# A change to a kernel

A Trainium2 kernel in raw Bass. Each change is traced through the code before it is run; then its result is given, and at the end why.

## The inputs

From the reference program:

~~~python
D_MODEL = 1024
BATCH = 1
SEQ = 256
DEPTH = 2
CHUNK = 64
Q_BLOCK = 128
ROPE_THETA = 500000.0
NORM_EPS = 1e-6
N_MIXERS = 2
DA_HEADS = 8
DA_HEAD_DIM = D_MODEL // (2 * DA_HEADS)
DA_ROT = DA_HEAD_DIM // 4
MLA_HEADS = 16
MLA_Q_RANK = 384
MLA_KV_RANK = 256
MLA_NOPE = 64
MLA_ROPE = 32
MLA_V = 64
FFN_HIDDEN = 2816
CONV_WIDTH = 3
N_DA_LAYERS = (DEPTH + N_MIXERS - 1) // N_MIXERS
N_MLA_LAYERS = DEPTH // N_MIXERS
N_CONV_LAYERS = (DEPTH + N_MIXERS - 1) // N_MIXERS
N_ATTN_LAYERS = DEPTH // N_MIXERS
N_HEADS = 16
N_KV_HEADS = 4
HEAD_DIM = D_MODEL // N_HEADS
GROUP = N_HEADS // N_KV_HEADS
WINDOW = 128
BLOCK = 128
NEG_INF = -1e30
N_BUCKETS = 32
MAX_DISTANCE = 128
PEER_HEADS = 8
N_KEYS = 128
N_EXPERTS = N_KEYS * N_KEYS
PEER_TOPK = 16
QUERY_DIM = 256
SUB_DIM = QUERY_DIM // 2
PEER_CHUNK = 128
RMS_EPS = 1e-6
_drawn_inputs = setup_inputs
def setup_inputs(seed=0):
    out = dict(first_inputs(seed))
    for name, value in second_inputs(seed + 1).items():
        if name != "x":
            out[name + "_2"] = value
    return out
def setup_inputs(seed=0):
    import zlib
    import numpy as np
    out = dict(_drawn_inputs(seed))
    spreads = {}
    factors = {'attn_norm_g': 2.85,
     'ffn_norm_g': 4.421,
     'da_subln_g': 4.836,
     'mla_q_norm_g': 8.0,
     'mla_kv_norm_g': 8.0,
     'ffn_conv_b': 4.578,
     'final_norm_g': 4.127,
     'attn_norm_g_2': 8.0,
     'attn_sink_2': 8.0,
     'rel_bias_2': 8.0,
     'ffn_norm_g_2': 8.0,
     'peer_w_q_2': 3.814,
     'peer_subkeys_2': 3.816,
     'peer_u_2': 4.225,
     'peer_v_2': 3.794,
     'final_norm_g_2': 2.879}
    for name, (base, spread) in spreads.items():
        noise = np.random.default_rng([zlib.crc32(name.encode()), seed]).standard_normal(out[name].shape)
        drawn = base * np.exp(spread * noise) if base else spread * noise
        out[name] = __import__('jax').numpy.asarray(drawn.astype(out[name].dtype))
    for name, factor in factors.items():
        out[name] = (out[name] * factor).astype(out[name].dtype)
    return out
~~~

## The kernel

This version passes the check below. Parts that the changes do not touch are left out, as marked.

~~~python
from contextlib import ExitStack
import numpy as np
import concourse.bass as bass
from concourse import mybir
ALU = mybir.AluOpType
ACT = mybir.ActivationFunctionType
AX = mybir.AxisListType
F32 = mybir.dt.float32
F32R = mybir.dt.float32r
U32 = mybir.dt.uint32
P = 128
T = 256
# ... lines 13 to 80 left out
LEAD = 38
# ... lines 82 to 87 left out
def program(nc, I, consts, hot, laid_columns, laid_rows, out):
    plan = {}
    at = [0, 0]
    def linear(name, blocks, groups):
        plan[name] = (at[0], at[1])
# ... lines 93 to 99 left out
    linear("mla_in", 6, 2)
# ... lines 101 to 111 left out
    linear("gqa_qkv", 12, 3)
# ... lines 113 to 121 left out
    for b in range(2):
        sizes[plan["mla_in"][0] + 4 + b] = 4 * 160
# ... lines 124 to 132 left out
    def v_block(layer, i):
        B = plan[f"peer{layer}"][0] + LEAD
        if i < LEAD - 1:
            return B + i
        return B + 2 * i - LEAD + 2 - (1 if i == P - 1 else 0)
    with ExitStack() as ctx:
# ... lines 139 to 161 left out
        Ah = sb("Ah", [P, 2, T], F32R)
        Al = sb("Al", [P, 2, T], F32R)
# ... lines 164 to 168 left out
        gl = sb("gl", [P, 2, T])
        kept = sb("kept", [P, KEPT - IN_X - 20, T])
        Af = kept[:, 0:2, :]
# ... lines 172 to 196 left out
        def lead_row(layer, j):
# ... lines 198 to 206 left out
            return gl[:, j % 2, :]
# ... lines 208 to 210 left out
        def S(name):
            if name not in sems:
                sems[name] = ctx.enter_context(nc.semaphore(name))
            return sems[name]
        raw_in = [S(f"raw_in{i}") for i in range(RING)]
        hi_made, lo_made, split_used = S("hi_made"), S("lo_made"), S("split_used")
# ... lines 217 to 261 left out
        da.S, da.PT = view(12288, 16, 384), view(18432, 4, 384)
# ... lines 263 to 279 left out
        mla.S, mla.PT = view(17728, 16, 384), view(23872, 8, 384)
# ... lines 281 to 298 left out
        gqa.S, gqa.PT = view(7168, 16, 512), view(23552, 4, 512)
# ... lines 300 to 340 left out
        G = view(0, P, T)
# ... lines 342 to 348 left out
        for name, kcs in (("n0", 8), ("oda", 8), ("n1", 8), ("n2", 8), ("mcq", 3), ("mck", 2), ("omla", 8), ("n3", 8),
# ... lines 350 to 353 left out
        for i, (name, adds, j) in enumerate((("n0", 0, 0), ("n1", 4, 0), ("n2", 8, 1), ("n3", 12, 1), ("f0", 16, 2), ("n4", 20, 2),
                                             ("n5", 24, 3), ("n6", 28, 4), ("n7", 32, 4), ("f1", 36, 5))):
            norms[name] = (i, adds, j)
        halves = {name: 2 * n for n, name in enumerate(("n1", "n2", "n3", "n5", "n6", "n7", "f1"))}
        BEHIND = ("n0", "n2", "n6")
# ... lines 359 to 361 left out
        tcopies = {"da_qkv": 0, "mla_in": 6, "mla_uq": 8, "mla_ukv": 11, "gqa_qkv": 15}
# ... lines 363 to 370 left out
        def _(pe):
# ... lines 372 to 410 left out
            def rows_group(B, G0, per, ncol, k0=0, ex=0, behind=None):
                pair = 2 * (G0 % 2)
                kc, last = k0, k0 + sum(per) - 1
                for b, m in enumerate(per):
                    pe.wait_ge(lo_made, made(B + b) + ex)
# ... lines 416 to 423 left out
                    i.then_inc(split_used, 1)
# ... lines 425 to 427 left out
            def cols_group(B, G0, ex=0):
                pair = 2 * (G0 % 2)
                for b in range(4):
                    pe.wait_ge(lo_made, made(B + b) + ex)
# ... lines 432 to 437 left out
                    i.then_inc(split_used, 1)
                fresh[0] = None
            def paired_group(B, G0, ex=0):
                pair = 2 * (G0 % 2)
                for b in range(4):
                    pe.wait_ge(lo_made, made(B + b) + ex)
# ... lines 444 to 450 left out
                    i.then_inc(split_used, 1)
                fresh[0] = None
            def wide(name, ah, al, kcs, within={}):
# ... lines 454 to 473 left out
                for kc in range(kcs - 2):
# ... lines 475 to 479 left out
                    i.then_inc(split_used, 1)
                if name in ("down0", "down1"):
                    pe.wait_ge(S("act_lo"), 11 * (int(name[-1]) + 1))
                for t in range(TT):
                    for h in range(2):
                        for kc in (kcs - 2, kcs - 1):
# ... lines 486 to 489 left out
                            if t and h:
                                i.then_inc(split_used, 1)
# ... lines 492 to 530 left out
            def attention(a, groups):
# ... lines 532 to 582 left out
                        i = pe.matmul(PS[:, b, t * T:(t + 1) * T], anti,
                                      gqkv[:, t, (GQA_H + GQA_KV) * GQA_DH:(GQA_H + 2 * GQA_KV) * GQA_DH], start=True, stop=True)
                    i.then_inc(aux_full, 1)
                def pairs(s):
                    for j in new_pairs(a, s) if s < a.nsub else ():
                        pair(j)
                def step(s, paired=False):
                    if not paired:
                        pairs(s)
                    if s < a.nsub:
                        scores(s)
                    if 0 <= s - 5 < a.nsub:
                        turn_weights(s - 5)
                    if s == 7:
                        for g in groups:
                            acc_ready(g)
                        if a is gqa:
                            pe.wait_ge(S("v_turned"), 1)
                        if a is da:
                            pe.wait_ge(S("copied_act"), 6)
                            pe.wait_ge(S("copied_dve"), 6)
                    if s >= 7:
                        values(s - 7)
                    elif paired:
                        pairs(s + 1)
                    if a is not da and s >= a.nsub + 5:
                        turn_heads(a, (0,) if s == a.nsub + 5 else (1, 2), bank)
                def rest(first, paired=False):
                    for s in range(first, a.nsub + 7):
                        step(s, paired and s == first)
                    ao = S(f"{nm}_o_read")
                    acc_free[groups[-1]] = acc_free[groups[-1] - 1] = [(ao, 2 * DA_H if a is da else 4)]
                    bank_free[4] = [(ao, 2 * DA_H if a is da else 5)]
                return step, rest, pairs, turn_v
            def peer(layer):
                B, G0 = plan[f"peer{layer}"]
                a0 = layer * P
                h_summed, a_made = S("h_summed"), S("a_made")
                h0 = (P - LEAD) * layer - LEAD
                def hidden(i, ex=0, exa=0):
                    n = u_block(layer, i)
                    pe.wait_ge(lo_made, made(n) + ex)
                    if i >= LEAD + 2:
                        pe.wait_ge(h_summed, h0 + i - 1 + exa)
                    elif layer:
                        pe.wait_ge(h_summed, P - LEAD)
                    s = n % RING
                    both = PS[:, 6 + i % 2, :].rearrange("p (c t) -> p c t", c=2)
                    for k in range(KD):
                        if i == LEAD and k % 2 == 0:
                            pe.wait_ge(S("x_low"), 4 * layer + k // 2 + 1)
                        pe.matmul(both, hi[:, s, k * P:(k + 1) * P], xx[:, :, k, :], start=k == 0, stop=False)
                    for k in range(KD):
                        m = pe.matmul(both[:, 0, :], lo[:, s, k * P:(k + 1) * P], xh[:, k, :], start=False, stop=k == KD - 1)
                    m.then_inc(split_used, 1)
                def values(i, ex=0, exa=0):
                    n = v_block(layer, i)
                    pe.wait_ge(lo_made, made(n) + ex)
                    pe.wait_ge(a_made, a0 + i + 1 + exa)
                    s = n % RING
                    for t in range(TT):
                        for h in range(2):
                            ts = slice(t * P, (t + 1) * P)
                            w = slice(h * 512, (h + 1) * 512)
                            m = mm3(PS[:, 2 * ((G0 + h) % 2) + t, :], Ah[:, i % 2, ts], Al[:, i % 2, ts],
                                    hi[:, s, w], lo[:, s, w], i == 0, i == P - 1)
                            if i == P - 1 and not (t and h):
                                m.then_inc(part_summed, 1)
                    m.then_inc(split_used, 1)
                pe.wait_ge(S("lead_gelu"), LEAD * (layer + 1) - 1)
                for i in range(4):
                    values(i)
                for b in range(4, 8):
                    for s, v in bank_free[b]:
                        pe.wait_ge(s, v)
                with pe.Fori(0, (LEAD - 6) // 4, 1) as it:
                    for i in range(4, 8):
                        values(i, it * 4, it * 4)
                values(LEAD - 2)
                for i in (LEAD, LEAD + 1):
                    hidden(i)
                    values(i - 1)
                with pe.Fori(0, (P - LEAD - 2) // 4, 1) as it:
                    for i in range(LEAD + 2, LEAD + 6):
                        hidden(i, it * 8, it * 4)
                        values(i - 1, it * 8, it * 4)
                values(P - 1)
                for h in range(2):
                    acc_free[G0 + h] = [(x_new, xadds[f"peer{layer}"] + 3 + h)]
            def routing(layer):
                wq = f"wq{layer}"
                B, G0 = plan[wq]
                ra, rd = S("rq_act"), S("rq_dve")
                def scores(j):
                    pe.wait_ge(ra, 4 * layer + j + 1)
# ... lines 678 to 694 left out
                def lead(j):
# ... lines 696 to 711 left out
                    if j < THREE:
# ... lines 713 to 720 left out
                        m.then_inc(split_used, 1)
# ... lines 722 to 730 left out
                    m.then_inc(split_used, 1)
# ... lines 732 to 825 left out
            norm("n2")
            rows_linear("mla_in", [([2] * 4, 512, 0), ([4, 4], 160, 0)])
# ... lines 828 to 851 left out
            for layer in range(2):
                if layer:
                    norm("n6")
                    B, G1 = plan["gqa_qkv"]
                    G0 = plan["gqa_wo"][1]
                    step, rest, pairs, turn_v = attention(gqa, (G0, G0 + 1))
                    for g in range(3):
# ... lines 859 to 861 left out
                        acc_free[G1 + g] = [(s, tcopies["gqa_qkv"] + g + 1) for s in tcopy]
# ... lines 863 to 873 left out
        def _(act):
            cp = nc.scalar
            def split(B, size=BLK, ex=0):
                s = B % RING
                act.wait_ge(raw_in[s], landed[B] + 4 * ex)
                if B >= RING:
                    act.wait_ge(split_used, B - RING + 1 + ex)
                cp.activation(hi[:, s, 0:size], raw[:, s, 0:size], ACT.Copy).then_inc(hi_made, 1)
            nxt = [0]
            def splits_to(B):
                while nxt[0] < B:
                    split(nxt[0], sizes.get(nxt[0], BLK))
                    nxt[0] += 1
            def turned(name, gain, first=0, ks=None):
                base, kcs = xt[name]
                for k in range(kcs) if ks is None else ks:
                    if k % 2 == 0:
                        act.wait_ge(aux_full, aux_at[(name, k // 2)])
                        b = aux_bank[(name, k // 2)]
                    sc = 1.0 if gain is None else (pT[:, gain + k:gain + k + 1] if isinstance(gain, int) else gain)
                    cp.activation(xh[:, first + k, :], PS[:, b, (k % 2) * T:(k % 2 + 1) * T], ACT.Copy,
                                  scale=sc).then_inc(xt_hi, 1)
            def norm(name, gain=None):
                i, adds, j = norms[name]
                def scale(t):
                    act.wait_ge(S("rstd_made"), 2 * i + t + 1)
                    cp.activation(XS[:, t, 512:D], X[:, t, 512:D], ACT.Copy, scale=rstd[:, t:t + 1]).then_inc(xs_made, 1)
                def root(t):
                    act.wait_ge(S("half_summed"), halves[name] + t + 1)
                    act.wait_ge(sq_made, 4 * i + 2 * t + 2)
                    cp.activation(ss[:, 6 + t:7 + t], ss[:, 2 * t + 1:2 * t + 2], ACT.Sqrt, bias=eps_half[:, t:t + 1]).then_inc(rt_made, 1)
                whole = name not in ("f0", "f1") + BEHIND
                if not adds:
                    act.wait_ge(S("set_up"), 1)
                cp.activation(small[:, 58:59], ss[:, 4:5], ACT.Sqrt)
                for q, (t, w) in enumerate(quarters):
                    if adds:
                        act.wait_ge(x_new, adds - 3 + q)
                    elif q % 2 == 0:
                        act.wait_ge(S(f"x_in{t}"), 16)
                    cp.activation(XS[:, t, w], X[:, t, w], ACT.Square, scale=0.5 * D ** -0.5,
                                  accum_out=ss[:, q:q + 1]).then_inc(sq_made, 1)
                    if q == (2 if name in ("n6", "f1") else 1):
                        root(0)
                    if q == 2 and whole:
# ... lines 919 to 924 stand in the diff
                if whole:
                    scale(1)
                if gain is not None:
                    turned(name, gain)
            def two_norms(gain):
                i = norms["f0"][0]
                def root_both(t):
                    act.wait_ge(ms_made, 2 * i + 2 * t + 2)
                    cp.activation(rt2[:, t:t + 1], ms2[:, t:t + 1], ACT.Sqrt).then_inc(rt_made, 1)
                def scale(t):
                    act.wait_ge(S("rstd_made"), 2 * i + t + 1)
                    cp.activation(XS[:, t, 512:D], XS[:, t, 512:D], ACT.Copy, scale=rs2[:, t:t + 1]).then_inc(xs_made, 1)
                cp.activation(small[:, 58:59], ss[:, 4:5], ACT.Sqrt)
                for q, (t, w) in enumerate(quarters):
                    act.wait_ge(x_new, norms["f0"][1] - 3 + q)
                    cp.activation(junk[:, t, w], X[:, t, w], ACT.Square, scale=0.5 * D ** -0.5,
                                  accum_out=ss[:, q:q + 1]).then_inc(sq_made, 1)
                    act.wait_ge(S("y_made"), q + 1)
                    cp.activation(junk2[:, t, w], XS[:, t, w], ACT.Square, scale=0.5 * D ** -0.5,
                                  accum_out=sy[:, q:q + 1]).then_inc(sq_made, 1)
                    if q == 1:
                        root_both(0)
                scale(0)
                root_both(1)
                scale(1)
                turned("n4", gain)
                for t in range(TT):
                    cp.activation(ss[:, 6 + t:7 + t], ss[:, 4 + t:5 + t], ACT.Sqrt).then_inc(rt_made, 1)
            def rows_copy(name, g, G0, size, dst, bank_ex=0, ex=0):
                cp.copy(dst(0), PS[:, 2 * (G0 % 2), 0:size]).then_inc(S("copied_act"), 1)
            def attention(a):
                nm = a.name
                w_all = P * len(a.blocks)
# ... lines 958 to 1029 left out
            def after(B):
                act.wait_ge(split_used, B)
# ... lines 1032 to 1055 left out
            def qkv_copy(g, it=0):
                ex = it * 2
                act.wait_ge(split_used, B + 4 * g + 4 + ex * 4)
# ... lines 1059 to 1087 left out
            def ffn(layer, nm, gain):
# ... lines 1089 to 1092 left out
                def conv_a(g, it=0):
                    act.wait_ge(split_used, B + 4 * g + 4 + it * 8)
# ... lines 1095 to 1131 left out
            norm("n2", G_ATTN + KD)
            def rows_linear(name, groups, dst, after=(), normed=None):
# ... lines 1134 to 1140 left out
                def copy(g):
                    act.wait_ge(split_used, ends[g])
# ... lines 1143 to 1156 left out
            copies = tcopies["mla_in"]
# ... lines 1158 to 1168 left out
            rows_linear("mla_in", [([2] * 4, 512, 0), ([4, 4], 160, 0)],
                        lambda t, g: proj[:, t, 0:512] if g == 0 else proj[:, t, 512:672], {0: q_part}, "n2")
# ... lines 1171 to 1179 left out
            for g in range(4):
                act.wait_ge(split_used, B + g + 1)
# ... lines 1182 to 1190 left out
            for g in range(6):
                if g < 5:
                    splits_to(B + 4 * g + 8)
                if g < 2:
                    act.wait_ge(split_used, B + 4 * g + 4)
# ... lines 1196 to 1209 left out
            def routing(layer):
# ... lines 1211 to 1218 left out
                def u_high(j):
                    n = u_block(layer, j)
                    act.wait_ge(raw_in[n % RING], landed[n])
                    if j >= 4:
                        act.wait_ge(split_used, u_block(layer, j - 4) + 1)
                    cp.activation(lead_hi(j), raw[:, n % RING, :], ACT.Copy).then_inc(S("u_high"), 1)
                splits_to(B + 4)
                for g in range(4):
# ... lines 1227 to 1231 left out
                    act.wait_ge(split_used, B + 4 * g + 4)
# ... lines 1233 to 1237 left out
                def lead(j):
                    act.wait_ge(split_used, u_block(layer, j) + 1)
# ... lines 1240 to 1258 left out
                def batch(b):
                    act.wait_ge(aux_full, n0 + b + 1)
                    src = PS[:, 4 + (n0 + b) % 4, :].rearrange("p (t i) -> p t i", t=4)
                    dst = G[:, :, 4 * b:4 * b + 4].rearrange("p i t -> p t i")
# ... lines 1263 to 1281 left out
            def peer(layer, lead):
                B, _ = plan[f"peer{layer}"]
                a0 = layer * P
                M = B + LEAD
                h0 = LEAD * layer
                def gelu(i, exa=0):
                    act.wait_ge(S("h_summed"), (P - LEAD) * layer + i - LEAD + 1 + exa)
                    cp.activation(gl[:, i % 2, :], gl[:, i % 2, :], ACT.Gelu).then_inc(S("gelu_made"), 1)
                def lead_high(i, ex=0):
                    act.wait_ge(S("lead_weighed"), h0 + i + 1 + ex)
                    if i >= 2:
                        act.wait_ge(split_used, v_block(layer, i - 2) + 1 + ex)
                    g = G[:, bass.ds(i + ex, 1), :].rearrange("p a b -> p (a b)")
                    cp.activation(Ah[:, i % 2, :], g, ACT.Copy).then_inc(S("lead_high"), 1)
# ... lines 1296 to 1331 left out
            B, G0 = plan["gqa_qkv"]
            def group_copy(g):
                act.wait_ge(split_used, B + 4 * g + 4)
# ... lines 1335 to 1357 left out
        def _(dve):
# ... lines 1359 to 1370 left out
            def split(B, size=BLK, ex=0):
                s = B % RING
                dve.wait_ge(hi_made, made(B) + ex)
                V.tensor_tensor(lo[:, s, 0:size], raw[:, s, 0:size], hi[:, s, 0:size].bitcast(F32),
                                ALU.subtract).then_inc(lo_made, 1)
# ... lines 1376 to 1384 left out
            def exp_small(x, n, ni, r, p):
                link(V.tensor_scalar(x, x, -87.0, 88.0, ALU.max, ALU.min))
                link(V.tensor_scalar(n, x, 1.0 / float(np.log(2.0)), 12582912.0, ALU.mult, ALU.add))
                link(V.tensor_scalar(n, n, 12582912.0, None, ALU.subtract))
# ... lines 1389 to 1402 left out
            def splits_to(B):
                while nxt[0] < B:
                    split(nxt[0], sizes.get(nxt[0], BLK))
                    nxt[0] += 1
            def turned(name, gain, first=0, ks=None):
                base, kcs = xt[name]
                for k in range(kcs) if ks is None else ks:
# ... lines 1410 to 1413 left out
                    if gain is None:
                        i = V.tensor_tensor(xl[:, first + k, :], src, xhk, ALU.subtract)
                    else:
                        g = pT[:, gain + k:gain + k + 1] if isinstance(gain, int) else gain
                        i = V.scalar_tensor_tensor(xl[:, first + k, :], src, g, xhk, ALU.mult, ALU.subtract)
# ... lines 1419 to 1428 left out
                                    ALU.add).then_inc(ms_made, 1)
            def half_sum(name, t):
                dve.wait_ge(sq_made, 4 * norms[name][0] + 2 * t + 1)
                V.tensor_scalar(eps_half[:, t:t + 1], ss[:, 2 * t:2 * t + 1], EPS / 4, None, ALU.add).then_inc(S("half_summed"), 1)
            def root(name, t):
                i, adds, j = norms[name]
                dve.wait_ge(ms_made, 2 * i + t + 1)
                dve.wait_ge(rt_made, 2 * i + t + 1)
                rsqrt_one(ss[:, 4 + t:5 + t], ss[:, 6 + t:7 + t], rstd[:, t:t + 1], rstd[:, 2 + t:3 + t]).then_inc(S("rstd_made"), 1)
            def scaled(name, t):
                i, adds, j = norms[name]
                dve.wait_ge(S("rstd_made"), 2 * i + t + 1)
                if name == "f1":
                    dve.wait_ge(S("gain_in"), 32)
                    for w in ((slice(0, 512), slice(512, D)) if t else (slice(0, D),)):
                        V.scalar_tensor_tensor(XS[:, t, w], X[:, t, w], rstd[:, t:t + 1], fing[:, w], ALU.mult,
                                               ALU.mult).then_inc(S("final_made"), 1)
                else:
                    V.tensor_scalar(XS[:, t, 0:512], X[:, t, 0:512], rstd[:, t:t + 1], None, ALU.mult).then_inc(xs_made, 1)
            def add_x(name, B_end, then, gain):
                _, G0 = plan[name]
                if "peer" in name:
                    dve.wait_ge(S("x_back"), 16 * (int(name[-1]) + 1))
                for q, (t, w) in enumerate(quarters):
                    if q < 3:
                        dve.wait_ge(part_summed, 3 * list(xadds).index(name) + q + 1)
                    else:
                        mean(then, 0)
                        if "peer" not in name:
                            root(then, 0)
                        dve.wait_ge(split_used, B_end)
                    V.tensor_tensor(X[:, t, w], X[:, t, w], PS[:, 2 * ((G0 + q % 2) % 2) + t, :], ALU.add).then_inc(x_new, 1)
                    if q % 2:
# ... lines 1462 to 1467 stand in the diff
                    root(then, 1)
                    return
                if "peer" in name:
                    root(then, 0)
                scaled(then, 0)
                mean(then, 1)
                root(then, 1)
                scaled(then, 1)
                if gain is not None:
                    turned(then, gain)
            def two_norms(gain):
                i, adds, _ = norms["f0"]
                _, G0 = plan["down1"]
                def add(q):
                    t, w = quarters[q]
                    if q < 3:
                        dve.wait_ge(part_summed, 3 * list(xadds).index("down1") + q + 1)
                    else:
                        dve.wait_ge(split_used, plan["down1"][0] + FT)
                    V.tensor_tensor(X[:, t, w], X[:, t, w], PS[:, 2 * ((G0 + q % 2) % 2) + t, :], ALU.add).then_inc(x_new, 1)
                    dve.wait_ge(x_new, adds - 3 + q)
                    V.tensor_tensor(XS[:, t, w], X[:, t, w], fing[:, w], ALU.mult).then_inc(S("y_made"), 1)
                def means(t):
                    dve.wait_ge(sq_made, 4 * i + 4 * t + 3)
                    V.tensor_scalar(ss[:, 4 + t:5 + t], ss[:, 2 * t:2 * t + 1], ss[:, 2 * t + 1:2 * t + 2], EPS / 4, ALU.add,
                                    ALU.add).then_inc(ms_made, 1)
                    dve.wait_ge(ms_made, 2 * i + 2 * t + 1)
                    link(V.tensor_scalar(tmp2[:, t:t + 1], ss[:, 4 + t:5 + t], EPS, sy[:, 2 * t:2 * t + 1], ALU.mult, ALU.add))
                    dve.wait_ge(sq_made, 4 * i + 4 * t + 4)
                    V.tensor_tensor(ms2[:, t:t + 1], tmp2[:, t:t + 1], sy[:, 2 * t + 1:2 * t + 2], ALU.add).then_inc(ms_made, 1)
                def root_both(t):
                    dve.wait_ge(rt_made, 2 * i + t + 1)
                    rsqrt_one(ms2[:, t:t + 1], rt2[:, t:t + 1], rs2[:, t:t + 1], tmp2[:, t:t + 1]).then_inc(S("rstd_made"), 1)
# ... lines 1501 to 1531 left out
            def rope(x1, x2, cos, sin, t1, t2, o1=None, o2=None):
# ... lines 1533 to 1535 left out
                last([V.tensor_tensor(o1, o1, t2, ALU.subtract), V.tensor_tensor(o2, o2, t1, ALU.add)])
# ... lines 1537 to 1671 left out
            def qkv_copy(g, it=0):
                dve.wait_ge(split_used, B + 4 * g + 4 + it * 8)
# ... lines 1674 to 1682 left out
            def parameters():
# ... lines 1684 to 1691 left out
                link(V.tensor_tensor(neg_lam, lam_sum[:, 1:2], lam_sum[:, 0:1], ALU.subtract))
# ... lines 1693 to 1735 left out
            def ffn(layer):
# ... lines 1737 to 1760 left out
                def lo_out(g, it=0):
                    dve.wait_ge(S("act_hi"), base + g + 1 + it * 2)
                    V.tensor_tensor(actL[:, bass.ds(2 * g + it * 4, 2), :].rearrange("p a b -> p (a b)"), prod[:, g % 2, :],
                                    actH[:, bass.ds(2 * g + it * 4, 2), :].rearrange("p a b -> p (a b)").bitcast(F32),
                                    ALU.subtract).then_inc(S("act_lo"), 1)
# ... lines 1766 to 1792 left out
                wide(f"down{layer}", 22, *(("f0", G_CONV2) if layer else ("n2", G_ATTN + KD)))
            ffn(0)
            def rows_linear(name, groups, dst, after=(), normed=None):
# ... lines 1796 to 1803 left out
                for g in range(len(groups)):
                    if g + 1 < len(groups):
                        one(g + 1)
                    dve.wait_ge(split_used, ends[g])
# ... lines 1808 to 1824 left out
            def q_part():
                dve.wait_ge(S("copied_act"), tcopies["mla_in"] + 1)
                scaled_part(0, 0, MLA_QR)
                splits_to(plan["mla_uq"][0] + 1)
            rows_linear("mla_in", [([2] * 4, 512, 0), ([4, 4], 160, 0)],
                        lambda t, g: proj[:, t, 0:512] if g == 0 else proj[:, t, 512:672], {0: q_part}, "n2")
# ... lines 1831 to 1834 left out
            dve.wait_ge(S("copied_act"), tcopies["mla_in"] + 2)
# ... lines 1836 to 1857 left out
            for g in range(4):
                dve.wait_ge(split_used, B + g + 1)
# ... lines 1860 to 1874 left out
            for g in range(6):
# ... lines 1876 to 1882 left out
                if g in (2, 3):
                    dve.wait_ge(S("mix_read"), 2)
                    dve.wait_ge(split_used, B + 4 * g + 4)
# ... lines 1886 to 1895 left out
                if g >= 4:
                    if g == 5:
                        splits_to(plan["cout"][0] + RING - 1)
                    dve.wait_ge(split_used, B + 4 * g + 4)
# ... lines 1900 to 1906 left out
                    V.tensor_tensor(actL[:, half, :], cvY[:, g - 4], actH[:, half, :].bitcast(F32), ALU.subtract).then_inc(S("mix_lo"), 1)
            wide("cout", 8, "n5", G_FFN2)
            def routing(layer):
# ... lines 1910 to 1927 left out
                for g in range(4):
                    if g < 3:
                        splits_to(B + 4 * g + 8)
                    dve.wait_ge(split_used, B + 4 * g + 4)
# ... lines 1932 to 1950 left out
                V.tensor_tensor(cand2[:, :, :, 0:TOPK], tv, tv[:, :, :, 0:1].to_broadcast([P, TT, PH, TOPK]), ALU.subtract).then_inc(step, 1)
# ... lines 1952 to 1957 left out
                for r, step_p, first in ((ra, TOPK, 0), (rb, CUT, WHOLE * TOPK - WHOLE * CUT)):
                    link(V.tensor_scalar(r, tpf, 1.0 / step_p, -first / step_p - (step_p - 1) / (2.0 * step_p), ALU.mult, ALU.add))
                    link(V.tensor_scalar(r, r, whole, None, ALU.add))
                    link(V.tensor_scalar(r, r, whole, None, ALU.subtract))
# ... lines 1962 to 1965 left out
                V.tensor_tensor(rb, tpf, rows_end[:, 0], ALU.subtract).then_inc(S("places_made"), 1)
# ... lines 1967 to 2000 left out
                def batch(b, ex=0):
                    if b >= HOTS:
                        dve.wait_ge(aux_full, n0 + b - HOTS + 1 + ex)
                    first = oh[:, b % HOTS].rearrange("p c x -> p (c x)")[:, 0:5 * P].rearrange("p (t i) -> p t i", t=5)
                    chosen = (firsts[:, bass.ds(b + ex, 1), :].rearrange("p b t -> p (b t)").unsqueeze(2)
                              .to_broadcast([P, 5, P]))
                    V.tensor_tensor(first, iota5, chosen, ALU.is_equal).then_inc(hot, 1)
                    for k in range(3):
                        t = 4 * b + k + 4 * ex
# ... lines 2010 to 2016 left out
            def peer(layer):
                B, _ = plan[f"peer{layer}"]
                M = B + LEAD
                dve.wait_ge(S("dense_read"), 64 * (layer + 1))
                def weigh_lead(i):
                    dve.wait_ge(S("lead_gelu"), LEAD * layer + i + 1)
                    V.tensor_tensor(G[:, i, :], G[:, i, :], lead_row(layer, i), ALU.mult).then_inc(S("lead_weighed"), 1)
                def x_low(n):
                    w = slice(2 * n, 2 * n + 2)
                    V.tensor_tensor(xl[:, w, :], xw[:, w, :], xh[:, w, :].bitcast(F32),
                                    ALU.subtract).then_inc(S("x_low"), 1)
                def lead_low(i):
                    dve.wait_ge(S("lead_high"), LEAD * layer + i + 1)
                    if i < 2:
                        dve.wait_ge(S("lead_weighed"), LEAD * layer + 4)
                    else:
                        dve.wait_ge(split_used, v_block(layer, i - 2) + 1)
                    V.tensor_tensor(Al[:, i % 2, :], G[:, i, :], Ah[:, i % 2, :].bitcast(F32), ALU.subtract).then_inc(S("a_made"), 1)
                for i in range(8):
                    weigh_lead(i)
                lead_low(0)
                lead_low(1)
                for p in range(3):
                    for i in range(4 * p + 8, 4 * p + 12):
                        weigh_lead(i)
                    split(M + p)
                for p in range(3, LEAD + 3):
                    if 4 <= p < LEAD + 2:
                        lead_low(p - 2)
                    if p + 17 < LEAD:
                        weigh_lead(p + 17)
                    elif p + 13 < LEAD:
                        x_low(p + 17 - LEAD)
                    split(M + p)
                def add_parts(i, ex=0):
                    dve.wait_ge(split_used, u_block(layer, i) + 1 + 2 * ex)
                    dve.wait_ge(S("a_made"), P * layer + i - 1 + ex)
                    V.tensor_reduce(gl[:, i % 2, :], PS[:, 6 + i % 2, :].rearrange("p (c t) -> p t c", c=2), AX.X,
                                    ALU.add).then_inc(S("h_summed"), 1)
                p0 = LEAD + 3
                with dve.Fori(0, (P - LEAD - 2) // 2, 1) as it:
                    for x in range(2):
                        add_parts(LEAD + x, it * 2)
                        split(M + p0 + 2 * x, BLK, it * 4)
                        split(M + p0 + 2 * x + 1, BLK, it * 4)
# ... lines 2062 to 2067 stand in the diff
                add_x(f"peer{layer}", B + 2 * P, *(("f1", None) if layer else ("n6", G_ATTN2)))
            routing(0)
            peer(0)
            clear_keys(gqa)
            B, G0 = plan["gqa_qkv"]
            copies = tcopies["gqa_qkv"]
            rows = S("gqa_rows_ready")
            def group_copy(g):
                dve.wait_ge(split_used, B + 4 * g + 4)
                dve.wait_ge(S("rstd_made"), 2 * norms["n6"][0] + 2)
                V.tensor_scalar(gqkv[:, 1, qkv_cols[g]:qkv_cols[g] + 512], PS[:, 2 * ((G0 + g) % 2) + 1, :], rstd[:, 1:2], None,
                                ALU.mult).then_inc(S("copied_dve"), 1)
            def both_copied(g):
                dve.wait_ge(S("copied_act"), copies + g + 1)
                dve.wait_ge(S("copied_dve"), copies + g + 1)
            one, rest = attention(gqa)
            splits_to(B + 8)
            group_copy(0)
            both_copied(0)
            last([V.tensor_copy(kdup[:, t], gqkv[:, t, D:D + GQA_KV * GQA_DH].rearrange("p (g d) -> p g d", d=GQA_DH)
                                .unsqueeze(2).to_broadcast([P, GQA_KV, 2, GQA_DH])) for t in range(TT)])
            V.tensor_copy(small[:, 5:6], neg_lam).then_inc(rows, 1)
            splits_to(B + 12)
            group_copy(1)
            both_copied(1)
            V.tensor_copy(small[:, 5:6], neg_lam).then_inc(rows, 1)
            for s in range(3):
                one(s)
            group_copy(2)
            both_copied(2)
            V.tensor_copy(small[:, 5:6], neg_lam).then_inc(rows, 1)
            rest(3)
            wide("gqa_wo", 8, "n7", G_FFN2 + KD)
# ... lines 2101 to 2103 left out
        def _(pool):
# ... lines 2105 to 2120 left out
            for layer in range(2):
                if layer:
                    attention(gqa)
                a0 = layer * P
                pool.wait_ge(split_used, plan[f"wq{layer}"][0] + 4)
# ... lines 2126 to 2129 left out
                def u_low(j):
                    n = u_block(layer, j)
                    pool.wait_ge(S("u_high"), THREE * layer + j + 1)
                    last = u_block(layer, 0)
                    pool.wait_ge(split_used, u_block(layer, j - 4) + 1 if j >= 4 else last - (last - j - 1) % RING)
                    nc.gpsimd.tensor_tensor(lo[:, j % RING, :], raw[:, n % RING, :], lead_hi(j).bitcast(F32),
                                            ALU.subtract).then_inc(S("u_low"), 1)
                for j in range(THREE_FIRST):
                    u_low(j)
                pool.wait_ge(S("cands_made"), layer + 1)
                for j in range(THREE_FIRST, THREE):
                    u_low(j)
                pool.wait_ge(S("places_made"), layer + 1)
                st = seltmp[1]
                for m in range(DVE_KEYS, TOPK):
                    nc.gpsimd.tensor_scalar(st[:, :, :, m], tijf[:, 1].rearrange("p t h k -> p (t h) k"), float(m), 1.0,
                                            ALU.is_equal, ALU.mult).then_inc(S("keys_compared"), 1)
                pool.wait_ge(S("keys_compared"), (TOPK - DVE_KEYS) * (layer + 1))
                keys = sif.rearrange("p t (h c) k -> p (t h) c k", c=2)[:, :, 1, DVE_KEYS:]
                nc.gpsimd.tensor_tensor(st[:, :, :, DVE_KEYS:], st[:, :, :, DVE_KEYS:],
                                        keys.unsqueeze(2).to_broadcast([P, TT * PH, TOPK, TOPK - DVE_KEYS]),
                                        ALU.mult).then_inc(S("keys_picked"), 1)
                def weigh(i, ex=0):
                    pool.wait_ge(S("gelu_made"), (P - LEAD) * layer + i - LEAD + 1 + ex)
                    pool.wait_ge(split_used, v_block(layer, i - 2) + 1 + 2 * ex)
                    s = i % 2
                    g = G[:, bass.ds(i + ex, 1), :].rearrange("p a b -> p (a b)")
                    nc.gpsimd.tensor_tensor(Af[:, s, :], gl[:, s, :], g, ALU.mult).then_inc(S("a_raw"), 1)
                    nc.gpsimd.tensor_tensor(Ah[:, s, :], gl[:, s, :], g, ALU.mult).then_inc(S("a_raw"), 1)
                    pool.wait_ge(S("a_raw"), 2 * ((P - LEAD) * layer + i - LEAD) + 2 + 2 * ex)
                    nc.gpsimd.tensor_tensor(Al[:, s, :], Af[:, s, :], Ah[:, s, :].bitcast(F32), ALU.subtract).then_inc(S("a_made"), 1)
                weigh(LEAD)
# ... lines 2162 to 2168 stand in the diff
                sp.dma_start(X[:, t, :], I["x"][0][t * P:(t + 1) * P, :]).then_inc(S(f"x_in{t}"), 16)
                if t == 0:
                    sp.dma_start(con[:, 0:P], consts[:, 0:P]).then_inc(S("ident_in"), 16)
            sp.dma_start(pT[:, 0:KD], laid_columns[:, 0:KD]).then_inc(S("first_gain_in"), 16)
            def load(dst, src):
                sp.dma_start(dst, src).then_inc(params_in, 16)
            def parameters():
                sp.dma_start(pT[:, KD:], laid_columns[:, KD:]).then_inc(S("columns_in"), 16)
                load(con[:, P:], consts[:, P:])
                load(lamv, laid_rows[:, 0:4 * DA_DH].rearrange("o (k d) -> o k d", d=DA_DH).to_broadcast([P, 4, DA_DH]))
                load(sinks, laid_rows[:, 4 * DA_DH:].to_broadcast([P, GQA_H]))
                load(subg, I["da_subln_g"].rearrange("l (p o) -> p (l o)", o=1))
                load(hotv[0:BUCKETS + 1, :], hot[:, 0:512])
                load(relv[0:BUCKETS, :], I["rel_bias_2"])
                load(relv[BUCKETS:BUCKETS + 1, :], hot[BUCKETS:BUCKETS + 1, 512:])
            def block_in(B, src, ex=0, shape=None):
                s = B % RING
                if B >= RING:
                    if B - RING in lead_lows:
                        sp.wait_ge(S("u_low"), lead_lows[B - RING])
                    elif B - RING in leads:
                        sp.wait_ge(split_used, B - RING + 1)
                    else:
                        sp.wait_ge(lo_made, made(B - RING) + ex)
                n = 1
                for d in src.shape[1:]:
                    n *= d
                dst = raw[:, s, 0:n]
                if len(src.shape) == 3:
                    dst = dst.rearrange("p (a b) -> p a b", a=src.shape[1])
                elif len(src.shape) == 4:
                    dst = dst.rearrange("p (a b c) -> p a b c", a=src.shape[1], b=src.shape[2])
                sp.dma_start(dst, src).then_inc(raw_in[s], 16)
# ... lines 2202 to 2207 left out
            def ffn(layer):
# ... lines 2209 to 2211 left out
                def group(it):
                    for b in range(4):
                        s = (B + b) % RING
                        sp.wait_ge(lo_made, made(B + b - RING) + it * 4)
# ... lines 2216 to 2218 left out
                        sp.dma_start(dst, src).then_inc(raw_in[s], 16)
                with sp.Fori(0, 11, 1) as it:
# ... lines 2221 to 2235 left out
            B = plan["mla_in"][0]
# ... lines 2237 to 2251 left out
            sp.wait_ge(split_used, plan["up1"][0] + 44)
            sp.dma_start(fing, I["final_norm_g"].unsqueeze(0).to_broadcast([P, D])).then_inc(S("gain_in"), 16)
            even("cin", I["conv_w_in_2"][0], 6, (2, 3, 4, 5, 0, 1))
            wide("cout", I["conv_w_out_2"][0], KD)
            def peer(layer):
                B = plan[f"peer{layer}"][0]
                u, v = I["peer_u_2"][layer], I["peer_v_2"][layer]
                def u_in(i, ex=0, exb=0):
                    block_in(u_block(layer, i), u[bass.ds(i * P + ex * P, P), :], exb)
                def v_in(i, ex=0, exb=0):
                    block_in(v_block(layer, i), v[bass.ds(i * P + ex * P, P), :], exb)
                for i in range(LEAD):
                    u_in(i)
                    if i == 0:
                        sp.wait_ge(xs_made, 4 * norms["n7" if layer else "n5"][2] + 4)
                        sp.dma_start(aside, X[:, :, :]).then_inc(S("x_aside"), 16)
                for i in range(4):
                    v_in(i)
                with sp.Fori(0, (LEAD - 6) // 4, 1) as it:
                    for i in range(4, 8):
                        v_in(i, it * 4, it * 4)
                v_in(LEAD - 2)
                sp.wait_ge(S("lead_weighed"), LEAD * layer + KEPT)
                sp.wait_ge(S("x_aside"), 16 * (layer + 1))
                sp.dma_start(X[:, :, :], aside).then_inc(S("x_back"), 16)
                with sp.Fori(0, (P - LEAD) // 2, 1) as it:
                    for i in (LEAD, LEAD + 1):
                        u_in(i, it * 2, it * 4)
                        v_in(i - 1, it * 2, it * 4)
                v_in(P - 1)
            even("wq0", I["peer_w_q_2"][0], 4)
            peer(0)
            even("gqa_qkv", I["attn_w_qkv_2"][0], 3, (2, 0, 1))
            sp.wait_ge(split_used, plan["gqa_qkv"][0] + 4)
            sp.wait_ge(S("table_out"), 16)
            for n in range(1, 4):
                bias_heads(sp, n)
            wide("gqa_wo", I["attn_w_o_2"][0], KD)
            even("wq1", I["peer_w_q_2"][1], 4)
            peer(1)
            sp.wait_ge(S("a_made"), 2 * P)
            sp.dma_start(fing, I["final_norm_g_2"].unsqueeze(0).to_broadcast([P, D])).then_inc(S("gain_in"), 16)
            sp.wait_ge(S("gain_in"), 32)
_INS = ["x", "attn_norm_g", "ffn_norm_g", "da_w_qkv", "da_lam_q1", "da_lam_k1", "da_lam_q2", "da_lam_k2",
        "da_subln_g", "da_w_o", "mla_w_in", "mla_q_norm_g", "mla_kv_norm_g", "mla_w_uq", "mla_w_ukv", "mla_w_o",
        "ffn_w_up", "ffn_conv_w", "ffn_conv_b", "ffn_w_down", "final_norm_g", "conv_norm_g_2", "conv_w_in_2",
        "conv_w_2", "conv_w_out_2", "attn_norm_g_2", "attn_w_qkv_2", "attn_sink_2", "attn_w_o_2", "rel_bias_2",
        "ffn_norm_g_2", "peer_w_q_2", "peer_subkeys_2", "peer_u_2", "peer_v_2", "final_norm_g_2"]
_COLUMNS = ["attn_norm_g", "ffn_norm_g", "mla_q_norm_g", "mla_kv_norm_g", "conv_norm_g_2", "attn_norm_g_2", "ffn_norm_g_2",
            "conv_w_2", "ffn_conv_w", "ffn_conv_b"]
_ROWS = ["da_lam_q1", "da_lam_q2", "da_lam_k1", "da_lam_k2", "attn_sink_2"]
def kernel(**inputs):
    import concourse.bacc as bacc
    from concourse.bass_utils import run_bass_kernel_spmd
    nc = bacc.Bacc("TRN2", target_bir_lowering=False, num_devices=1, dynamic_dma_scratch_size=1024)
    arrays, I = {}, {}
    for name in _INS:
        if name in _COLUMNS or name in _ROWS:
            continue
        a = np.asarray(inputs[name])
        if name == "peer_u_2":
            a = a.reshape(2, P, P, KD, P).transpose(0, 1, 4, 3, 2).reshape(2, P * P, D)
        if name == "peer_subkeys_2":
            a = a.reshape(2, 2 * PH, P, P).transpose(0, 3, 1, 2)
        a = np.ascontiguousarray(a)
        arrays["in_" + name] = a
        I[name] = nc.dram_tensor("in_" + name, a.shape, mybir.dt.from_np(a.dtype), kind="ExternalInput").ap()
    columns = [np.asarray(inputs[name]).reshape(-1, P) for name in _COLUMNS[:-2]]
    for l in range(2):
        columns += [np.asarray(inputs[name])[l].reshape(-1, P) for name in _COLUMNS[-2:]]
    rows = [np.asarray(inputs[name]).reshape(1, -1) for name in _ROWS]
    laid = []
    for name, a in (("laid_columns", np.concatenate(columns).T), ("laid_rows", np.concatenate(rows, axis=1))):
        arrays[name] = np.ascontiguousarray(a)
        laid.append(nc.dram_tensor(name, a.shape, F32, kind="ExternalInput").ap())
    packed, hot = shape_constants()
    arrays["shape_constants"], arrays["bucket_rows"] = packed, hot
# ... lines 2329 to 2334 left out
~~~

## The check

Each version is built for the chip and then run in the instruction-level simulator with its race detector on. The run must end, and the outputs must be finite and agree with the reference within bounds. A version can fail by a data race, a semaphore race, a deadlock, NaN or inf, wrong values, a read of memory that it has not written, or a refusal by the build. The simulator fills memory that was never written with NaN and refuses most reads of bytes that still belong to an earlier tile.

## Change 1, to the kernel above

~~~diff
--- before.py
+++ after.py
@@ -919,6 +919,7 @@
                         scale(0)
                 if name in BEHIND:
                     turned(name, gain)
+                    splits_to(plan["mla_in" if name == "n2" else "gqa_qkv"][0] + 4)
                     root(1)
                     return
                 root(1)
@@ -1462,6 +1463,7 @@
                         half_sum(then, t)
                 if then in BEHIND:
                     turned(then, gain)
+                    splits_to(B_end + 4)
                     mean(then, 1)
                     if "peer" in name:
                         root(then, 0)
@@ -2062,6 +2064,15 @@
                 add_parts(P - 2)
                 split(B + 2 * P - 1)
                 add_parts(P - 1)
+                last_row = (P - LEAD) * (layer + 1)
+                s = (P - 1) % 2
+                dve.wait_ge(S("gelu_made"), last_row)
+                dve.wait_ge(split_used, v_block(layer, P - 3) + 1)
+                dve.wait_ge(S("a_raw"), 2 * last_row - 2)
+                V.tensor_tensor(Af[:, s, :], gl[:, s, :], G[:, P - 1, :], ALU.mult).then_inc(S("a_raw"), 1)
+                V.tensor_tensor(Ah[:, s, :], gl[:, s, :], G[:, P - 1, :], ALU.mult).then_inc(S("a_raw"), 1)
+                dve.wait_ge(S("a_raw"), 2 * last_row)
+                V.tensor_tensor(Al[:, s, :], Af[:, s, :], Ah[:, s, :].bitcast(F32), ALU.subtract).then_inc(S("a_made"), 1)
                 nxt[0] = B + 2 * P
                 if layer == 0:
                     splits_to(B + 2 * P + 2)
@@ -2162,7 +2173,6 @@
                 with pool.Fori(0, (P - LEAD - 2) // 2, 1) as it:
                     for i in (LEAD + 1, LEAD + 2):
                         weigh(i, it * 2)
-                weigh(P - 1)
         @block.sync
         def _(sp):
             for t in range(TT):
~~~

### Trace

1. Hunks, in order.
 - ACT `norm`, the `BEHIND` branch: adds `splits_to(plan["mla_in" if name == "n2" else "gqa_qkv"][0] + 4)` between `turned` and `root(1)`. It touches `hi`, `raw`, `raw_in`, `split_used`, `hi_made`, `nxt`.
 - DVE `add_x`: adds `splits_to(B_end + 4)` between `turned` and `mean(then, 1)`. It touches `lo`, `raw`, `hi`, `lo_made`.
 - DVE `peer`: adds the weighing of row P-1 with `Af`, `Ah`, `Al`, `gl`, `G`, `a_raw`, `a_made`.
 - Pool: removes `weigh(P - 1)`.

2. Hunk 4 against hunk 3: is each row made exactly once? Pool does `weigh(LEAD)` = row 38, then (128-38-2)//2 = 44 trips of two rows, 39 to 126. That is 89 rows; row 127 is now DVE's. `last_row` is 90 for layer 0 and 180 for layer 1. The removed call waited for `gelu_made` at 90*layer + 127-38+1 = 90*(layer+1), the same value, and for `v_block(layer, 125) + 1`, the same block. Counts of `a_raw` (two per row) and `a_made` (one per row) are unchanged, so PE's `a0 + i + 1` for row 127 is met.

3. Does the engine switch leave a race on row 127's buffers? s = 1. `Ah[:, 1]` and `Al[:, 1]` were last read by PE for row 125, closed by the `split_used` wait on `v_block(layer, P - 3) + 1`. PE's row 125 needed `a_made` for that row, so Pool's reads of `Af[:, 1]` and `Ah[:, 1]` had completed too. The `a_raw` wait at 2*last_row-2 orders DVE's increments after Pool's 89 pairs: 178 in layer 0, then 180 before `Al` is written. In layer 1 Pool's first increments come after `gelu_made` 91, which follows layer 0's end. The operands are SBUF with the dtypes the Pool form used. That hunk holds.

4. Hunk 2: can DVE wait for itself? `add_x` ends in a `BEHIND` norm for n2 (down0) and n6 (peer0). DVE's `split` waits `hi_made`; ACT makes those blocks after its own `turned`, before `root(1)`. ACT's `root(1)` needs `half_summed`, which DVE issues before `turned`. For n6 blocks B_end and B_end+1 were already split by `splits_to(B + 2 * P + 2)`, so `nxt` skips them. No cycle shows for these two names.

5. Hunk 1: which names reach the new line? `BEHIND = ("n0", "n2", "n6")`. For n2 the target is `mla_in` + 4, for n6 `gqa_qkv` + 4. For n0 the conditional also takes the `else`: `plan["gqa_qkv"][0] + 4`. Does n0 go through this function on ACT? `norms["n0"]` is (0, 0, 0), the only entry with `adds` 0, and the function has branches for just that: `if not adds: act.wait_ge(S("set_up"), 1)` and `act.wait_ge(S(f"x_in{t}"), 16)`. The call itself is left out, but these branches serve nothing else.

6. What does ACT issue then? n0 comes first, with `nxt` at or near 0. The loop `while nxt[0] < B` emits a split for every block through da_qkv, the attention outputs, both FFNs, the mla layer, the convolution, wq0 and all 256 blocks of peer0, up to gqa_qkv + 4. From block RING on, each waits `act.wait_ge(split_used, B - RING + 1 + ex)`, so ACT can run at most RING blocks ahead of PE.

7. Can PE keep consuming? `split_used` rises as PE uses blocks. PE's linear groups alternate two bank pairs, `pair = 2 * (G0 % 2)`, so the third da_qkv group needs group 0's banks copied out. `tcopies` gives da_qkv six copies, from 0 to 6 (mla_in begins at 6). `qkv_copy` on ACT, counted by `copied_act`, drains the token-half 0 of each group, and it stands after n0's norm in ACT's stream. For t=1, a `BEHIND` copy needs `rstd`, as `group_copy` shows with `rstd_made` at 2*index+2; that follows `rt_made` from `root(1)`, also behind the splits on ACT.

8. So ACT holds at a split whose `split_used` value PE reaches only after a later group; PE holds for a bank that ACT must copy; DVE holds for `rt_made` or `hi_made`. The Trainium skill's PSUM page calls the ScalarE queue strict FIFO, so `root(1)` and the copies cannot overtake the waiting splits. Even if PE got further, attention needs ACT's later work, and peer's first lead blocks are made by `u_high`, also later on ACT. RING's exact value is left out, but a ring holding several hundred blocks of 1024 fp32 (4 KiB per partition each) cannot fit the 224 KiB partition. The cycle therefore holds for any possible RING.

9. Weighing: the row-127 move and DVE's early splits close. The `else` arm for n0 is met first, at the start of the run, on every schedule. An earlier refusal by the build is possible only through unseen lines. The forecast is a hang with ACT in a split wait, PE on a PSUM bank or an operand, and DVE on ACT.

Verdict before the run: it deadlocks (chance of passing: 5 in 100).

### Result

The version failed with a semaphore race.

~~~text
SemaphoreRace: DVE (I-14824) increments semaphore 161:a_made from 127 to 128 and is not ordered after PE (I-6160)'s wait for it >= 127, which can be met by Pool (I-16452) (incremented it to 127) and also by this update: on hardware the wait may pass after either.
~~~

## Trying a fix

PE's wait for `a_made` >= 127 is `values(126)` of layer 0; Pool's increment for row 126 meets it. DVE then raises `a_made` to 128 for row 127. DVE's `a_raw` wait of 178 covers Pool's two products of row 126, but Pool raises `a_made` only after a further subtract. The `a_made` wait in `add_parts(P - 1)` asks for 126. So nothing orders 128 after 127, nor after PE's wait. Removing `weigh(P - 1)` from Pool and adding DVE's `then_inc(S("a_made"), 1)` set it off; layer 1 has the same gap at 255. DVE must wait for `P * (layer + 1) - 1` before its increment. Placed before the products, the wait also puts all three row-127 operations behind Pool's row 126; Pool's loop and PE stay as they are.

~~~diff
--- before.py
+++ after.py
@@ -2070,4 +2070,5 @@
                 dve.wait_ge(split_used, v_block(layer, P - 3) + 1)
                 dve.wait_ge(S("a_raw"), 2 * last_row - 2)
+                dve.wait_ge(S("a_made"), P * (layer + 1) - 1)
                 V.tensor_tensor(Af[:, s, :], gl[:, s, :], G[:, P - 1, :], ALU.mult).then_inc(S("a_raw"), 1)
                 V.tensor_tensor(Ah[:, s, :], gl[:, s, :], G[:, P - 1, :], ALU.mult).then_inc(S("a_raw"), 1)
~~~

The new waits, 127 and 255, count every earlier `a_made` increment, so 128 and 256 follow those that PE counted. No cycle appears: Pool's row 126 needs `gelu_made`, whose `h_summed` DVE has already issued, and PE blocks already split. The feared n0 hang looks unlikely, since `halves` has no "n0" entry for `root` to use. The remaining risk is a second race in the early splits or in left-out users of row 127's buffers. Chance of passing: 86 in 100.

The patched version passed the check.

The run confirms that the wait for 127 and 255 closes the `a_made` race and that no second fault shows; the patched version was not run on a chip. The patch cures the fault. Placed before the products, the wait gives up their possible overlap with Pool's row-126 subtraction and leaves the `a_raw` wait just above it redundant. A place after `dve.wait_ge(S("a_raw"), 2 * last_row)` would also do. The early splits were not tested alone.

## Why change 1 failed

The deciding rule, part of how semaphores are counted here: an increment that a wait for at least a count did not count is safe when it is ordered after that wait, or after the increments that the wait counted. DVE's had neither order. In the kernel before the change Pool made rows 126 and 127 itself, in order.

By the code a chip could be harmed: DVE and Pool are unsynchronized engines, so PE could pass on DVE's increment and multiply a stale `Al[:, 0]`. Not run.

The trace in hindsight. Step 3 went wrong in its close, "That hunk holds". Its sentence "The `a_raw` wait at 2*last_row-2 orders DVE's increments after Pool's 89 pairs" is true but does not carry that far. The pairs are only the multiplies, and the count that PE reads is raised by the instruction after them. Step 2 checked that the `a_made` total was unchanged but not who supplies each count. Listing the two incrementers of `a_made` beside PE's wait for row 126 would have shown it.

Steps 5 to 9 are also false as a verdict. They inferred the `n0` call from `if not adds:` and made of it a hang on every schedule. The failing run reached the `a_made` increments of rows 126 and 127 in layer 0, and the patched version keeps that `splits_to` line and passes, so the claimed hang does not occur. The printed `halves` has no entry for `n0`, and ACT's `norm` calls `root(0)`, which reads `halves[name]`, for every name; so by these lines `n0` cannot go through this function and the `else` arm serves only `n6`. Step 9's "the row-127 move and DVE's early splits close" repeats step 3's error for the row-127 move.

To carry over. When one increment of a counted semaphore moves to another engine, look at every wait that does not count the moved increment. For a wait for at least a count, the moved increment is safe when it is ordered after that wait or after the increments that the wait counted. An order after an earlier instruction of the same chain gives neither, and an unchanged total does not show it.
